# A change to a kernel

A Trainium2 kernel in raw Bass. Each change is traced through the code before it is run; then its result is given, and at the end why.

## The inputs

From the reference program:

~~~python
D_MODEL = 1024
BATCH = 1
SEQ = 1024
DEPTH = 1
GRID_W = 64
CTX_LEN = 256
HY_WIDTH = D_MODEL // 4
NA_HEAD_DIM = 64
NA_WIDTH = D_MODEL // 2
NA_HEADS = NA_WIDTH // NA_HEAD_DIM
LRU_WIDTH = D_MODEL // 4
LRU_BLOCKS = 4
MIX_WIDTH = HY_WIDTH + NA_WIDTH + LRU_WIDTH
IN_WIDTH = 3 * HY_WIDTH + 3 * NA_WIDTH + 2 * LRU_WIDTH
HY_ORDER = 2
HY_SHORT_CONV = 3
HY_BANDS = 16
HY_EMB = 2 * HY_BANDS + 1
HY_FILTER_HIDDEN = 64
HY_FAST_DECAY = 0.3
HY_SLOW_DECAY = 1.5
HY_DECAY_TARGET = 1e-2
NA_WIN_ROWS = 8
NA_WIN_COLS = 16
NA_COL_BLOCK = 16
NA_KEY_COLS = 32
LRU_CONV = 4
LRU_C = 8.0
D_FF = -(-8 * D_MODEL // (3 * 256)) * 256
RMS_EPS = 1e-6
NEG_INF = -1e30
kernel_name = 'hybrid_hyena_natten_rglru_diffusion_block'
~~~

The reference program's inputs, by name, type and shape:

~~~text
x: float32 [1, 1024, 1024]
c: float32 [1, 1024]
ctx: float32 [1, 256, 1024]
c_ctx: float32 [1024]
ada_w: float32 [1, 1024, 6144]
ada_b: float32 [1, 6144]
g_mix_pre: float32 [1, 1024]
g_mix_post: float32 [1, 1024]
g_ffn_pre: float32 [1, 1024]
g_ffn_post: float32 [1, 1024]
w_in: float32 [1, 1024, 2816]
w_out: float32 [1, 1024, 1024]
hy_conv_w: float32 [1, 3, 768]
hy_conv_b: float32 [1, 768]
hy_f_w1: float32 [1, 33, 64]
hy_f_b1: float32 [1, 64]
hy_f_w2: float32 [1, 64, 64]
hy_f_b2: float32 [1, 64]
hy_f_w3: float32 [1, 64, 1024]
hy_f_freq: float32 [1, 2, 64]
hy_bias: float32 [1, 2, 256]
na_rpb: float32 [1, 8, 15, 31]
lru_conv_w: float32 [1, 4, 256]
lru_conv_b: float32 [1, 256]
lru_wa: float32 [1, 2, 4, 64, 64]
lru_ba: float32 [1, 2, 256]
lru_wi: float32 [1, 2, 4, 64, 64]
lru_bi: float32 [1, 2, 256]
lru_lam: float32 [1, 2, 256]
ffn_w_gu: float32 [1, 1024, 5632]
ffn_w_down: float32 [1, 2816, 1024]
~~~

## The kernel

This version passes the check below. Parts that the changes do not touch are left out, as marked.

~~~python
import math
from contextlib import ExitStack
import numpy as np
import concourse.bass as bass
from concourse import mybir
F32 = mybir.dt.float32
F32R = mybir.dt.float32r
ALU = mybir.AluOpType
ACT = mybir.ActivationFunctionType
AX = mybir.AxisListType.X
ds = bass.ds
P = 128
D = 1024
SEQ = 1024
CTX = 256
KT = D // P
HALF = 512
GRID_W = 64
# ... lines 19 to 24 left out
FT = FF // P
ALL = CTX + SEQ
NEG = -1e30
EPS = 1e-6
# ... lines 29 to 31 left out
J_OUT, J_PRE = 0, 16
# ... lines 33 to 42 left out
TURNS = ((0, 2), (2, 6), (6, 10))
RESTS_POOL = ((0, 1, 2), (0, 1, 2), (0, 2))
# ... lines 45 to 51 stand in the diff
def lat_jobs():
    out = [(fi, *THIRDS[c]) for c in range(3) for fi in range(2)]
# ... lines 54 to 57 left out
FIRST = [min(j for j, job in enumerate(JOBS) if job[0] == fi) for fi in range(len(FEATS))]
LAST = [max(j for j, job in enumerate(JOBS) if job[0] == fi) for fi in range(len(FEATS))]
# ... lines 60 to 94 left out
    for rb, kind, _ in TABLES:
# ... lines 96 to 125 left out
    for kind, (rb, cols, local_first) in enumerate(TABLES):
# ... lines 127 to 129 left out
BLOCKS_Q = blocks()
# ... lines 131 to 135 left out
def program(nc, A, out):
    ctx = ExitStack()
    with ctx:
        base = 16512
        def at(name, off, shape, dt=F32):
            return nc.alloc_sbuf_tensor_at(name, [P] + list(shape), dt, offset=base + off)
        def sem(name):
            return ctx.enter_context(nc.semaphore(name))
        P_HY, P_Q, P_KV, P_XG, H_, S_, SM = 24576, 49152, 65536, 116736, 124928, 157696, 206848
        arena = nc.alloc_sbuf_tensor("arena", [P, 212832 // 4], F32)
        raw = at("raw", 0, [2, D])
        w_hi = at("w_hi", 8192, [2, D], F32R)
        w_lo = at("w_lo", 16384, [2, D], F32R)
# ... lines 149 to 183 left out
        dec = at("dec", S_ + 40960, [KT, HY])
        xin = [at(f"xin{r}", a, [D]) for r, a in enumerate((90112, 94208, 98304, 102400, 114688, 118784))]
        late_tiles = [at("late0", H_ + 30720, [2, ALL]), at("late1", H_ + 71680, [2, ALL])]
        def xin_all(n):
            return late_tiles[n - 8][:, :, 6 * P:10 * P] if n >= 8 else xin[n % 6][:].rearrange("p (a c) -> p a c", a=2)
# ... lines 189 to 195 stand in the diff
        l_i = [at("l_i0", P_KV + 5120, [ALL]), at("l_i1", V_ + 15360, [ALL])]
        l_a = [at("l_a0", P_KV + 10240, [ALL]), at("l_a1", P_Q, [ALL])]
# ... lines 198 to 202 left out
        fx = at("fx", P_HY, [90, HY])
# ... lines 204 to 214 left out
        tb = [at("tb0", S_ + 36864, [T_COLS]), at("tb1", V_, [T_COLS])]
        vtm = at("vtm", S_, [4, 18, P])
        ada1 = at("ada1x", V_ + 10752, [2, D])
        pr = at("pr", P_KV + 40960, [2, 2, 640])
        pT = at("pT", P_HY + 8192, [2, 2, 5, P])
        zpad = at("zpad", H_ + 26624, [BIAS_R * BIAS_C])
        x1h = [at("x1a", S_, [KT, HALF]), at("x1b", S_ + 16384, [KT, HALF])]
        yo = [at("yo0", H_, [KT, HALF]), at("yo1", P_KV + 16384, [KT, HALF])]
# ... lines 223 to 243 stand in the diff
        u1 = at("u1", S_ + 32768, [KT, HALF])
        sq1 = at("sq1", P_KV, [KT, HALF])
        T_OFF = (40960, 57344, 73728, 24576, 90112)
        t_hi = [at(f"t_hi{r}", a, [4, HALF], F32R) for r, a in enumerate(T_OFF)]
        t_lo = [at(f"t_lo{r}", a + 8192, [4, HALF], F32R) for r, a in enumerate(T_OFF)]
        tsum = at("tsum", 106496, [2, 4, HALF])
        st1 = at("st1", S_, [2, HALF])
        st2 = at("st2", S_ + 4096, [2, HALF])
        whi = [at(f"whi{r}", S_ + 8192 + 2048 * r if r < 4 else S_, [HALF], F32R) for r in range(NP)]
# ... lines 253 to 259 left out
        c22 = at("c22", S_ + 2048, [HALF])
        th0 = at("th0", H_ + 12288, [HALF])
        th1 = at("th1", H_ + 14336, [HALF])
        ab = [at("ab0", H_ + 16384, [HALF]), at("ab1", H_ + 18432, [HALF])]
        a0f = at("a0f", H_ + 20480, [2, HALF])
# ... lines 265 to 271 stand in the diff
            n = -(-n // 32) * 32
            t = at(name, so[0], shape)
# ... lines 274 to 276 left out
        ident = small("ident", [P])
        ones = small("ones", [P])
# ... lines 279 to 289 left out
        gffn = small("gffn", [KT])
        dsh = small("dsh", [4])
        ssq = small("ssq", [10])
        rx = small("rx", [10])
# ... lines 294 to 296 left out
        var4 = small("var4", [4])
        vcol = small("vcol", [4])
        rcol = small("rcol", [4])
        rstd4 = small("rstd4", [4])
# ... lines 301 to 303 left out
        ps = ctx.enter_context(nc.psum_tensor("ps", [P, 8, 512], F32))
        raw_ld = [sem("raw_ld0"), sem("raw_ld1")]
        hi_done, lo_done, job_done, acc_free = sem("hi_done"), sem("lo_done"), sem("job_done"), sem("acc_free")
# ... lines 307 to 319 left out
        f1_ps, f1_cp, f1_ev, p_ok, v_ok, i2_ps, tab_ld = [sem(n) for n in ("f1_ps", "f1_cp", "f1_ev", "p_ok", "v_ok", "i2_ps", "tab_ld")]
# ... lines 321 to 324 left out
        dchain = sem("dchain")
        achain = sem("achain")
        cols_ps, cols_ok = sem("cols_ps"), sem("cols_ok")
        silt_ok, sil_ok, silp_ok = sem("silt_ok"), sem("sil_ok"), sem("silp_ok")
        f_ps, f_arg, f_sin = sem("f_ps"), sem("f_arg"), sem("f_sin")
        k_ps, k_abs, k_eo, k_fix, kc_ok = [sem(n) for n in ("k_ps", "k_abs", "k_eo", "k_fix", "kc_ok")]
        amix_ok = sem("amix_ok")
        x_sq, x_rs, x_sqrt, x_n, x_tp, x_mod, x_hi, x_lo = [sem("x_" + n) for n in ("sq", "rs", "sqrt", "n", "tp", "mod", "hi", "lo")]
        lw_ld, l_conv, l_gp, l_gate, l_dve, l_act, l_done, lam_a, lam_d = [
            sem(n) for n in ("lw_ld", "l_conv", "l_gp", "l_gate", "l_dve", "l_act", "l_done", "lam_a", "lam_d")]
        c_ok, c_tp, c_ev, z_ok, z_tp, z_ev = [sem(n) for n in ("c_ok", "c_tp", "c_ev", "z_ok", "z_tp", "z_ev")]
        mask_ld, rz_ok, rz_ld, rp_ld, rs_ld, v_tp, v_ev, kl_ok, t_ok, qk_done, mx_ok, exp_ok, t_done, pt_a, pv_done, ot_free, modp, tz_ok = [
            sem(n) for n in ("mask_ld", "rz_ok", "rz_ld", "rp_ld", "rs_ld", "v_tp", "v_ev", "kl_ok", "t_ok", "qk_done",
                             "mx_ok", "exp_ok", "t_done", "pt_a", "pv_done", "ot_free", "modp", "tz_ok")]
        g_ld = [sem("g_ld0"), sem("g_ld1")]
# ... lines 340 to 349 stand in the diff
        pc_ld, PC_LD0 = g_ld, 256
        a_out, A_OUT0 = lraw_ld, 176
# ... lines 352 to 354 left out
        cg_out, CG_OUT0 = ada_ld, 256
        p1_ps, P1_PS0 = ljob, 54
        p1_ev, P1_EV0 = lhi, 22
# ... lines 358 to 362 left out
        x1_out, X1_OUT0 = par_ld, 272
        x1_ld, X1_LD0 = flt_ld, 32
# ... lines 365 to 368 left out
        m_ev, M_EV0 = c_ok, 6
        gate_ok, GATE_OK0 = c_ev, 6
        a_ok, A_OK0 = tz_ok, 2
        a0_hi, A0_HI0 = e_hi, 8
        a0_lo, A0_LO0 = e_lod, 3
        a1_hi, A1_HI0 = l_gate, 24
        a1_lo, A1_LO0 = x_lod, 8
        y0_ps, Y0_PS0 = i2_ps, 8
        y0_d, Y0_D0 = l_done, 4
        y0_a, Y0_A0 = l_act, 10
        p1_d = nc.dram_tensor("p1_d", (FT, P, HALF), F32, kind="Internal").ap()
# ... lines 380 to 387 stand in the diff
        w_gu = A["ffn_w_gu"][0].rearrange("(k p) n -> p k n", p=P)
        w_dn = A["ffn_w_down"][0].rearrange("(k p) n -> p k n", p=P)
# ... lines 390 to 405 left out
        HS = [slice(0, HALF), slice(HALF, SEQ)]
# ... lines 407 to 409 left out
        def lat_pieces(j):
# ... lines 411 to 424 left out
            row, end = max(a - CTX, 0) // GRID_W, (z - CTX) // GRID_W
            while row < end:
                g, r = row // 4, row % 4
                n = min(4 - r, end - row)
                x0 = CTX + row * GRID_W - a
# ... lines 430 to 436 stand in the diff
            bank = ps[:, 4 + g % 4, :]
            if g < 16:
# ... lines 439 to 454 left out
        def _(sp):
# ... lines 456 to 472 left out
            sp.dma_start(ones[:], A["ones"]).then_inc(par_ld, 16)
            def raw_dma(b, J, src, nk=KT, first=False):
                if not first:
                    sp.wait_ge(lo_done, J - 1)
                sp.dma_start(raw[:, b, 0:nk * P].rearrange("p (k n) -> p k n", n=P), src).then_inc(raw_ld[b], 16)
            def phase(J0, pairs, src, begin=1):
                with sp.Fori(begin, pairs) as i:
                    for b in range(2):
                        raw_dma(b, i * 2 + (J0 + b), src(i, b))
            def pair0(J0, src):
# ... lines 483 to 489 stand in the diff
                sp.dma_start(dst[:, q, :].rearrange("p (k n) -> p k n", n=P), src).then_inc(landed[q], 16)
            def lat_raw(fi):
# ... lines 492 to 494 left out
                sp.dma_start(raw[:, fi % 2, :].rearrange("p (k n) -> p k n", n=P), w_in[:, :, f * P:(f + 1) * P]).then_inc(lraw_ld[fi % 2], 16)
            sp.dma_start(hrow[0:1, :], A["hy_bias"].rearrange("a o c -> a (o c)")).then_inc(par_ld, 16)
            def k_raw(n):
                if n >= 2:
                    sp.wait_ge(klo, n - 1)
                sp.dma_start(raw[:, n % 2, :], A["ktab"][:, n * SEQ:(n + 1) * SEQ]).then_inc(kraw_ld[n % 2], 16)
# ... lines 501 to 566 left out
            def fft_filter(o):
                for j in range(RAD):
                    dst = kf1[:, j] if o else kf0[0][:, j] if j < 6 else kf0[1][:, j - 6]
# ... lines 570 to 615 left out
            for q in range(4):
                sp.dma_start(xr2[0][:, q, :], x_tok[q * P:(q + 1) * P, :]).then_inc(xr_ld, 16)
            phase(J_OUT, 4, src_o, 2)
            pair0(J_OUT + 8, src_o)
            sp.wait_ge(m_lo, 15)
            for q in range(4):
                sp.dma_start(xr2[1][:, q, :], x_tok[(4 + q) * P:(5 + q) * P, :]).then_inc(xr_ld, 16)
            phase(J_OUT + 8, 4, src_o)
            def gate_dma(f):
# ... lines 625 to 631 stand in the diff
            def cg_store(f):
                sp.wait_ge(c_eva, C_EVA0 + f + 1)
                sp.dma_start(cg_d[f], st2[:, f % 2, :]).then_inc(cg_out[f % 2], 16)
# ... lines 635 to 658 left out
            def act0_dma(i):
                if i >= 2:
                    sp.wait_ge(a0_lo, A0_LO0 + i - 1)
                sp.wait_ge(a_out[0], A_OUT0 + 16 * (i + 1))
                sp.dma_start(a0f[:, i % 2, :], act_d[0, i]).then_inc(a0_ld[i % 2], 16)
            def act1_dma(i):
                if i < 4:
                    sp.wait_ge(a_ok, A_OK0 + 2 * FT)
                else:
                    sp.wait_ge(a1_lo, A1_LO0 + i - 3)
                sp.wait_ge(a_out[1], A_OUT0 + 16 * (i + 1))
                sp.dma_start(a1f[:, i % 4, :], act_d[1, i]).then_inc(a1_ld[i % 4], 16)
            gate_dma(0)
            gate_dma(1)
            sp.wait_ge(n_x1, KT)
            sp.dma_start(x1_d, x1h[0][:].rearrange("p k n -> p (k n)")).then_inc(x1_out, 16)
            for f in range(FT):
                if f >= 2:
# ... lines 677 to 684 stand in the diff
            cg_store(FT - 2)
# ... lines 686 to 688 left out
            for u in range(FT):
                if 1 <= u < FT - 1:
                    first_dma(u + 1)
                if u + 2 < FT:
# ... lines 693 to 698 stand in the diff
                    act0_dma(2)
                act_store(u, 0)
# ... lines 701 to 730 stand in the diff
                act.wait_ge(raw_ld[b], half * 16 + 16)
                if not isinstance(J, int) or J >= 2:
                    act.wait_ge(job_done, J - 1)
                act.activation(w_hi[:, b, :], raw[:, b, :], ACT.Copy).then_inc(hi_done, 1)
# ... lines 735 to 737 left out
            def mean_square(n):
                place = SQUARES.index(n)
# ... lines 740 to 800 left out
            def head_of(J):
                split(J, J // 2, J % 2)
# ... lines 803 to 966 left out
            for g in VALUES_ACT:
                act.wait_ge(v_tp, g + 1)
                dst, src = value_tiles(g)
                act.activation(dst, src, ACT.Copy).then_inc(v_ev, 1)
            for n in range(33):
                if n < 32:
                    kind = BLOCKS_Q[n % 8][2]
                    L = BLOCKS_Q[n % 8][3] + CTX
                    for e in range(2):
# ... lines 976 to 978 left out
                        if n == e == 0:
                            act.wait_ge(z_tp, 1)
                            dst, src = mixed_channels(0)
# ... lines 982 to 1009 left out
            def root(N):
                act.wait_ge(n_var, N + 1)
                act.activation(vcol[:], vcol[:], ACT.Sqrt).then_inc(n_sqrt, 1)
# ... lines 1013 to 1016 left out
            def x1_squares(h, ks):
                dst = sq1 if h else x1sq
# ... lines 1019 to 1066 left out
            def gate_silu(u, h):
# ... lines 1068 to 1072 left out
                else:
                    act.wait_ge(m_ev, M_EV0 + 6 * u + 6)
# ... lines 1075 to 1077 left out
            def act0_head(i):
                act.wait_ge(a0_ld[i % 2], A0_LD0 + 16 * (i // 2 + 1))
                if i >= 2:
                    act.wait_ge(job_done, J_DN + i - 1)
                act.activation(a0h[:, i % 2, :], a0f[:, i % 2, :], ACT.Copy).then_inc(a0_hi, 1)
            def act1_head(i):
                act.wait_ge(a1_ld[i % 4], A1_LD0 + 16 * (i // 4 + 1))
# ... lines 1085 to 1094 stand in the diff
                if f == 8:
                    input_sums(0)
                if f >= 19:
                    for r in ((0, 1, 2), (3,), (4,))[f - 19]:
# ... lines 1099 to 1106 stand in the diff
                else:
                    act0_head(0)
                    act0_head(1)
                gate_silu(u, 1)
            for i in range(FT + 1):
                if 0 < i < FT:
                    head_of(J_DN + i + 1)
                    if i + 1 < FT:
# ... lines 1115 to 1154 stand in the diff
                pool.wait_ge(hi_done, i * 2 + (J0 + b + 1))
                pool.tensor_tensor(w_lo[:, b, :], raw[:, b, :], w_hi[:, b, :].bitcast(F32), ALU.subtract).then_inc(lo_done, 1)
            pool.memset(zpad[0:HEADS, :], 0.0).then_inc(rz_ok, 1)
            pool.memset(silp[:], 0.0).then_inc(silp_ok, 1)
            def rest_of(J):
                rest(0, J - J % 2, J % 2)
# ... lines 1161 to 1259 left out
            for f in range(FT):
                rest_of(J_PRE + f)
# ... lines 1262 to 1264 left out
            for u in range(FT):
                if u:
                    for r in range(NP):
# ... lines 1268 to 1275 stand in the diff
                def __init__(self):
                    self.n, self.i, self.per = 0, None, 0
                def __call__(self, ins):
                    ins.then_inc(dchain, 1)
                    self.n += 1
                    dve.wait_ge(dchain, self.n if self.i is None else self.i * self.per + self.n)
# ... lines 1282 to 1678 left out
            for g in VALUES_DVE:
                dve.wait_ge(v_tp, g + 1)
                dst, src = value_tiles(g)
# ... lines 1682 to 1684 left out
            for n in range(34):
                if n < 32:
# ... lines 1687 to 1691 left out
                    for e in range(2):
                        dve.wait_ge(t_ok, 12 * hp + 2 * kind + e + 1)
                        dve.tensor_tensor_reduce(out=pr[:, n % 2, e, 0:L + CTX], in0=s_flat(e, kind), in1=tb[e][:, at0:at0 + L + CTX],
                                                 scale=-1.0, scalar=3.0e38, op0=ALU.add, op1=ALU.min,
                                                 accum_out=amin[:, n % 2, e:e + 1]).then_inc(mx_ok, 1)
                    if n == 0:
                        dve.wait_ge(z_tp, 2)
                        dst, src = mixed_channels(1)
# ... lines 1700 to 1717 left out
            def add_square(v, k, acc, tmp):
                link(dve.tensor_tensor(acc[:] if k == 0 else tmp[:], v, v, ALU.mult))
                if k:
                    link(dve.tensor_tensor(acc[:], acc[:], tmp[:], ALU.add))
            def variance_of(N):
                dve.wait_ge(n_ps, N + 1)
                dve.tensor_scalar(vcol[:], ps[:, SUM_BANK[N], 0:4], 1.0 / D, EPS, ALU.mult, ALU.add).then_inc(n_var, 1)
            def inverse_root(N):
                dve.wait_ge(n_sqrt, N + 1)
                dve.reciprocal(rcol[:], vcol[:]).then_inc(n_rc, 1)
                dve.wait_ge(n_rb, N_RB0 + N + 1)
            def rstd_of(N):
                variance_of(N)
                inverse_root(N)
            def add_mixed(h, k):
                T = KT * h + k
                link(dve.scalar_tensor_tensor(a_f[:], yo[h][:, k, :], gmix[:, k:k + 1], rstd[2 * h], ALU.mult, ALU.mult))
# ... lines 1735 to 1741 stand in the diff
                    dve.wait_ge(n_sq, KT * h + k + 1)
                    link(dve.tensor_tensor(nrm[:], src[:, 0, :] if k == 1 else nrm[:], src[:, k, :], ALU.add))
            def ffn_input(k):
                dve.scalar_tensor_tensor(u0[:, k, :], x1h[0][:, k, :], affn[:, k:k + 1], rstd[1], ALU.mult, ALU.mult).then_inc(n_h, 1)
            def ffn_rest(k):
                dve.wait_ge(n_h, k + 1)
                dve.wait_ge(n_hh, k + 1)
                dve.scalar_tensor_tensor(hb_lo[:, k, :], u0[:, k, :], mod[:, 24 + k, 0:1], hb_hi[:, k, :].bitcast(F32),
                                         ALU.add, ALU.subtract).then_inc(n_hl, 1)
# ... lines 1751 to 1753 left out
            dve.nop().then_inc(n_sum, 1)
# ... lines 1755 to 1849 left out
            for u in range(FT):
# ... lines 1851 to 1877 left out
                dve.tensor_tensor(c12[:], x, ps[:, base + 2, :], ALU.add).then_inc(m_ev, 1)
# ... lines 1879 to 1882 left out
            for i in range(FT + 1):
                if i and i + 1 < FT:
                    dve.wait_ge(a0_hi, A0_HI0 + i + 2)
                    dve.tensor_tensor(a0l[:, (i + 1) % 2, :], a0f[:, (i + 1) % 2, :], a0h[:, (i + 1) % 2, :].bitcast(F32),
                                      ALU.subtract).then_inc(a0_lo, 1)
# ... lines 1888 to 1935 stand in the diff
                pe.wait_ge(hi_done, J + 1)
                for i_, k in enumerate(order or range(nk)):
                    if ready:
                        ready(k)
                    for n, x in enumerate(rhs(k)):
                        pe.matmul(dst, w_hi[:, b, k * P:(k + 1) * P], x, start=start and i_ == 0 and n == 0, stop=False)
                if between:
                    between()
                pe.wait_ge(lo_done, J + 1)
                for k in range(nk):
                    ins = pe.matmul(dst, w_lo[:, b, k * P:(k + 1) * P], rhs(k)[0], start=False, stop=stop and k == nk - 1)
                ins.then_inc(job_done, 1)
                return ins
# ... lines 1949 to 2087 left out
            def lat_job(j, between=None):
                fi, a, z = JOBS[j]
                b = fi % 2
                dst = ps[:, j % 2, 0:z - a]
# ... lines 2092 to 2178 left out
            def scores(n):
# ... lines 2180 to 2186 left out
                for i, (q_, k_) in enumerate(((qh[b], kh[b]), (qh[b], kl[b]), (ql[b], kh[b]))):
                    for part in range(2):
                        for e in range(2):
                            hh = slice(64 * e, 64 * e + 64)
                            if part == 0:
                                rhs = k_[hh, CTX + 256 * rb:CTX + 256 * rb + KROWS * GRID_W].rearrange("p (g k) -> p g k", g=3)[:, :, 4 * BLOCK_COLS[cb]:4 * (BLOCK_COLS[cb] + w)]
                                dst = ps[:, 2 * e, 512 - L:512] if local_first else ps[:, 2 * e + 1, 0:L]
                            else:
                                rhs = k_[hh, 0:CTX]
                                dst = ps[:, 2 * e + 1, 0:CTX] if local_first else ps[:, 2 * e, 512 - CTX:512]
# ... lines 2197 to 2224 left out
            def turn(u):
                b, kind = u % 2, BLOCKS_Q[u % 8][2]
# ... lines 2227 to 2276 left out
            def sum_over_features(N, acc):
                pe.wait_ge(n_sum, N + 1)
                for q in range(4):
                    ins = pe.matmul(ps[:, SUM_BANK[N], q:q + 1], acc[:, q * P:(q + 1) * P], ones[:, 0:1], start=True, stop=True)
                ins.then_inc(n_ps, 1)
            def spread_root(N):
                pe.wait_ge(n_rc, N_RC0 + N + 1)
                for q in range(4):
                    ins = pe.matmul(ps[:, ROOT_BANK[N], q * P:(q + 1) * P], rcol[:, q:q + 1].broadcast_to([P, P]), ident[:], start=True, stop=True)
                ins.then_inc(n_rb, 1)
# ... lines 2287 to 2325 left out
            def first_half(f, s):
                b, J, dst = f % 2, J_PRE + f, ps[:, 4 * s + f % 2, :]
# ... lines 2328 to 2357 left out
            def pair_product(u, r):
                dst = ps[:, 2 + 3 * (u % 2) + (0, 1, 2, 0, 2)[r], :]
# ... lines 2360 to 2363 left out
                if u == 1 and r == 0:
                    pe.wait_ge(c_eva, C_EVA0 + FT)
                    pe.wait_ge(n_var, 4)
                if r >= 3:
                    pe.wait_ge(m_ev, M_EV0 + 6 * u + (2 if r == 3 else 4))
                pe.wait_ge(wh_ok, WH_OK0 + NP * u + r + 1)
                for j in range(4):
                    if u == 0:
                        pe.wait_ge(tl_ok, TL_OK0 + NP * j + r + 1)
                    for x in (t_hi[r], t_lo[r]):
                        pe.matmul(dst, whi[r][:, j * P:(j + 1) * P], x[:, j, :], start=j == 0 and x is t_hi[r], stop=False)
                pe.wait_ge(wl_ok, WL_OK0 + NP * u + r + 1)
# ... lines 2376 to 2474 stand in the diff
        'lru_lam', 'ffn_w_gu', 'ffn_w_down']
def kernel(**inputs):
# ... lines 2477 to 2488 left out
~~~

## The check

Each version is built for the chip and then run in the instruction-level simulator with its race detector on. The run must end, and the outputs must be finite and agree with the reference within bounds. A version can fail by a data race, a semaphore race, a deadlock, NaN or inf, wrong values, a read of memory that it has not written, or a refusal by the build. The simulator fills memory that was never written with NaN and refuses most reads of bytes that still belong to an earlier tile.

## Change 1, to the kernel above

~~~diff
--- before.py
+++ after.py
@@ -45,7 +45,9 @@
 J_DN = J_PRE + FT
 J_D2 = J_DN + FT
 NP = 5
-M_LAST = (2, 3, 0, 1, 4, 5, 6, 7)
+LATE = 4
+TURN_UNIT = 3
+PIECES = (("a", 0), ("a", 1), ("b", 0), ("b", 1), ("b", 2), ("b", 3), ("a", 2), ("a", 3), ("g", 0))
 FEATS = (18, 19, 20, 21) + tuple(range(6)) + tuple(range(10, 18)) + tuple(range(6, 10))
 THIRDS = ((0, 448), (448, 896), (896, ALL))
 HALVES = ((CTX, CTX + HALF), (CTX + HALF, ALL))
@@ -189,7 +191,6 @@
         def xin_cols(n, k):
             return xin_all(n)[:, k // 4, (k % 4) * P:(k % 4 + 1) * P]
         xstat = [at(f"xstat{r}", a, [D]) for r, a in enumerate((S_ + 32768, S_ + 36864, H_ + 12288))]
-        xres = at("xres", S_ + 32768, [2, D])
         V_ = P_KV + 20480
         l_u = [at("l_u0", V_, [ALL]), at("l_u1", V_ + 5120, [ALL])]
         l_r = [at("l_r0", P_KV, [ALL]), at("l_r1", V_ + 10240, [ALL])]
@@ -223,21 +224,20 @@
         hm_hi = [at(f"hm_hi{k}", P_KV + 2048 * k, [HALF], F32R) for k in range(KT)]
         hm_lo = [at(f"hm_lo{k}", 81920 + 2048 * k if k < 2 else H_ + 14336 + 2048 * k, [HALF], F32R) for k in range(KT)]
         xr2 = [at("xr2", P_HY + 8192, [4, D]), at("xr3", P_HY + 24576, [4, D])]
-        yd = at("yd", S_ + 32768, [KT, HALF])
+        yd = at("yd", S_ + 32768, [4, D])
         hb3_hi = at("hb3_hi", S_ + 32768, [KT, HALF], F32R)
         hb3_lo = at("hb3_lo", P_KV + 32768, [KT, HALF], F32R)
         ysq = at("ysq", S_ + 16384, [HALF])
         yacc = at("yacc", S_ + 18432, [HALF])
         x1sq = at("x1sq", H_ + 16384, [KT, HALF])
-        ost = at("ost", S_ + 32768, [4, D])
-        x1t = at("x1t", H_, [4, D])
-        yta = at("yta", H_ + 16384, [4, HALF])
-        ydg = at("ydg", H_ + 24576, [2, HALF])
+        grow = at("grow", S_ + 4096, [D])
+        x1t0 = [at("x1t0", S_ + 8192, [2, D]), at("x1t1", H_ + 8192, [2, D])]
         a_hi = at("a_hi", P_HY, [FT, HALF], F32R)
         a_lo = at("a_lo", P_HY + 45056, [FT, HALF], F32R)
         F0 = P_HY + 90112
-        g_t = at("g_t", F0, [HALF])
-        sq = at("sq", F0, [2, HALF])
+        wl_hi = [at(f"wl_hi{n}", P_HY + 4096 * n, [D], F32R) for n in range(LATE)]
+        wl_lo = [at(f"wl_lo{n}", P_HY + 45056 + 4096 * n, [D], F32R) for n in range(LATE)]
+        sq = at("sq", F0, [D])
         a_f = at("a_f", F0 + 4096, [HALF])
         nrm = at("nrm", F0 + 8192, [HALF])
         u0 = at("u0", P_HY, [KT, HALF])
@@ -265,7 +265,6 @@
         a0h = at("a0h", H_ + 24576, [2, HALF], F32R)
         a0l = at("a0l", H_ + 28672, [2, HALF], F32R)
         a1f = at("a1f", H_, [4, HALF])
-        sqf = at("sqf", H_ + 28672, [HALF])
         so = [SM]
         def small(name, shape):
             n = 4 * int(np.prod(shape))
@@ -340,10 +339,11 @@
         rpad = nc.dram_tensor("rpad", (HEADS, BIAS_R, BIAS_C), F32, kind="Internal").ap()
         rskew = nc.dram_tensor("rskew", (HEADS, 16, BIAS_R, 32), F32, kind="Internal").ap()
         m_ld, n_sum, y_sq = sem("m_ld"), sem("n_sum"), sem("y_sq")
-        m_hi, m_lo, xr_ld, t_ev, n_sq, n_ps, n_var, n_sqrt, n_fin, n_tp, n_x1, n_h, n_hh, n_hl, t_tp, y_add = [
-            sem(n) for n in ("m_hi", "m_lo", "xr_ld", "t_ev", "n_sq", "n_ps", "n_var", "n_sqrt", "n_fin",
-                             "n_tp", "n_x1", "n_h", "n_hh", "n_hl", "t_tp", "y_add")]
-        dn_free = sem("dn_free")
+        m_hi, m_lo, xr_ld, t_ev, n_sq, n_ps, n_var, n_sqrt, n_tp, n_x1, n_h, n_hh, n_hl, t_tp = [
+            sem(n) for n in ("m_hi", "m_lo", "xr_ld", "t_ev", "n_sq", "n_ps", "n_var", "n_sqrt",
+                             "n_tp", "n_x1", "n_h", "n_hh", "n_hl", "t_tp")]
+        xp_ld = [sem("xp_ld0"), sem("xp_ld1")]
+        xt_out = [sem("xt_out0"), sem("xt_out1")]
         n_rc, N_RC0 = f1_ps, 8
         n_rb, N_RB0 = f1_cp, 8
         raw2_ld, RAW2_LD0 = kspec_ld, 128
@@ -380,8 +380,9 @@
         cg_d = nc.dram_tensor("cg_d", (FT, P, HALF), F32, kind="Internal").ap()
         act_d = nc.dram_tensor("act_d", (2, FT, P, HALF), F32, kind="Internal").ap()
         x1_d = nc.dram_tensor("x1_d", (P, KT * HALF), F32, kind="Internal").ap()
+        x1t_d = nc.dram_tensor("x1t_d", (4, P, D), F32, kind="Internal").ap()
         late_ld = [sem("late_ld0"), sem("late_ld1")]
-        o_tp, o_ev, st_out = sem("o_tp"), sem("o_ev"), [sem("st_out0"), sem("st_out1")]
+        o_ev, st_out = sem("o_ev"), [sem("st_out0"), sem("st_out1")]
         block = ctx.enter_context(nc.Block())
         w_in = A["w_in"][0].rearrange("(k p) n -> p k n", p=P)
         w_out = A["w_out"][0].rearrange("(k p) n -> p k n", p=P)
@@ -430,7 +431,7 @@
                 out.append((lat[:, g, r:r + n, :], src[:, x0:x0 + n * GRID_W].rearrange("p (r c) -> p r c", c=GRID_W), 1.0))
                 row += n
             return out
-        SUM_BANK, ROOT_BANK = (6, 7, 6, 6, 0), (7, 6, 6, 6, 1)
+        SUM_BANK, ROOT_BANK = (6, 7, 6, 6), (7, 6, 6, 6)
         def turn_bank(T):
             return 2 + T % 4 if T < KT else (2, 3, 7)[(T - KT) % 3]
         def value_tiles(g):
@@ -483,7 +484,6 @@
                 for b in range(2):
                     raw_dma(b, J0 + b, src(0, b), first=J0 == 0)
             src_o = lambda i, b: w_out[:, :, ds((i * 2 + b) * P, P)]
-            src_d = lambda j: w_dn[:, j % 3 * KT:min(j % 3 * KT + KT, FT), j // 3 * P:(j // 3 + 1) * P]
             def ada_dma(dst, q, n, src, landed):
                 if n is not None:
                     sp.wait_ge(mod_rd, n)
@@ -625,7 +625,18 @@
                 raw_dma(f % 2, J_PRE + f, w_gu[:, :, f * P:(f + 1) * P])
             def rows_dma(i):
                 sp.wait_ge(lo_done, J_DN + i - 1)
-                sp.dma_start(raw[:, i % 2, :], w_dn[:, i, :]).then_inc(raw_ld[i % 2], 16)
+                sp.dma_start(raw[:, i % 2, :], w_dn[:, i % FT, :]).then_inc(raw_ld[i % 2], 16)
+            def piece_dma(q):
+                if q < 2:
+                    sp.wait_ge(lo_done, J_DN)
+                    sp.wait_ge(x1_out, X1_OUT0 + 16)
+                else:
+                    sp.wait_ge(xt_out[q % 2], 16)
+                sp.dma_start(raw[:, q % 2, :].rearrange("p (k n) -> p k n", n=P),
+                             x1_d.rearrange("p (k n) -> p k n", n=HALF)[:, :, q * P:(q + 1) * P]).then_inc(xp_ld[q % 2], 16)
+            def piece_store(q):
+                sp.wait_ge(t_ev, PIECES.index(("a", q)) + 1)
+                sp.dma_start(x1t_d[q], raw[:, q % 2, :]).then_inc(xt_out[q % 2], 16)
             def p1_store(f):
                 sp.wait_ge(p1_ev, P1_EV0 + f + 1)
                 sp.dma_start(p1_d[f], st1[:, f % 2, :]).then_inc(p1_out[f % 2], 16)
@@ -677,8 +688,6 @@
                     cg_store(f - 2)
                 if f + 2 < FT:
                     gate_dma(f + 2)
-                else:
-                    rows_dma(f + 2 - FT)
                 p1_store(f)
                 if f in (16, 18):
                     pair_dma((f - 16) // 2)
@@ -693,6 +702,13 @@
                     pair_dma(u + 2)
                 if u:
                     act_store(u - 1, 1)
+                if u in (1, 2, 7, 8):
+                    piece_dma((1, 2, 7, 8).index(u))
+                if u in (5, 6, 11, 12):
+                    piece_store((5, 6, 11, 12).index(u))
+                if u in (17, 18):
+                    sp.wait_ge(xt_out[u - 17], 32)
+                    rows_dma(u - 17)
                 if u in (2, 3):
                     act0_dma(u - 2)
                 if u == FT - 1:
@@ -701,30 +717,26 @@
             act_store(FT - 1, 1)
             act1_dma(0)
             act1_dma(1)
-            sp.wait_ge(x1_out, X1_OUT0 + 16)
-            for i in range(FT):
-                if i + 2 < FT:
-                    rows_dma(i + 2)
-                    if i + 3 < FT:
-                        act0_dma(i + 3)
-                    act1_dma(i + 2)
-                else:
-                    raw_dma(i % 2, J_DN + i + 2, src_d(i + 2 - FT))
-                if 3 <= i < 3 + KT:
-                    c = (i - 3) * HALF
-                    sp.dma_start(x1h[0][:, i - 3, :], x1_d[:, c:c + HALF]).then_inc(x1_ld, 16)
             def outputs(q):
                 sp.wait_ge(o_ev, q + 1)
-                sp.dma_start(out[0, q * P:(q + 1) * P, :], xres[:, q % 2, :]).then_inc(st_out[q % 2], 16)
-            for j in range(2, 24):
-                raw_dma(j % 2, J_D2 + j, src_d(j), FT - 2 * KT if j % 3 == 2 else KT)
-                if j in (11, 14, 17, 20):
-                    outputs((j - 11) // 3)
+                sp.dma_start(out[0, q * P:(q + 1) * P, :], yd[:, q, :]).then_inc(st_out[q % 2], 16)
+            for i in range(2 * FT - 2):
+                rows_dma(i + 2)
+                if i + 3 < FT:
+                    act0_dma(i + 3)
+                if i + 2 < FT:
+                    act1_dma(i + 2)
+                if 3 <= i < 7:
+                    q = i - 3
+                    sp.dma_start(x1t0[q // 2][:, q % 2, :], x1t_d[q]).then_inc(x1_ld, 16)
+                if FT + 5 <= i < FT + 9:
+                    outputs(i - FT - 5)
             for q in range(4):
-                sp.wait_ge(o_ev, 5 + q)
-                sp.dma_start(out[0, (4 + q) * P:(5 + q) * P, :], ost[:, q, :]).then_inc(st_out[q % 2], 16)
+                for h in range(2):
+                    sp.wait_ge(o_ev, 5 + 2 * q + h)
+                    sp.dma_start(out[0, (4 + q) * P:(5 + q) * P, HS[h]], yd[:, q, HS[h]]).then_inc(st_out[h], 16)
             for b in range(2):
-                sp.wait_ge(st_out[b], 64)
+                sp.wait_ge(st_out[b], 96)
         @block.scalar
         def _(act):
             def split(J, half, b):
@@ -1085,10 +1097,23 @@
                 if i == 0:
                     act.wait_ge(prod, PROD0 + NP * FT)
                 act.activation(a_hi[:, i, :], a1f[:, i % 4, :], ACT.Copy).then_inc(a1_hi, 1)
+            def turned(n):
+                kind, q = PIECES[n]
+                src = ps[:, 0:2, :].rearrange("p a b -> p (a b)")
+                act.wait_ge(t_tp, n + 1)
+                if kind == "a":
+                    act.activation(raw[:, q % 2, :], src, ACT.Copy).then_inc(t_ev, 1)
+                elif kind == "b":
+                    act.activation(x1h[1][:, :, q * P:(q + 1) * P], src.rearrange("p (k n) -> p k n", n=P), ACT.Copy).then_inc(t_ev, 1)
+                else:
+                    for r in range(2):
+                        act.wait_ge(cg_out[r], CG_OUT0 + 16 * FT // 2)
+                    act.activation(grow[:], src, ACT.Copy).then_inc(t_ev, 1)
             chain = {2: lambda: root(2), 3: lambda: x1_squares(1, range(4)), 4: lambda: x1_squares(1, range(4, 8)),
                      6: lambda: root(3), 9: lambda: input_sums(1), 11: lambda: input_sums(2), 13: lambda: input_sums(3)}
             for f in range(FT):
-                head_of(J_PRE + f + 1)
+                if f + 1 < FT:
+                    head_of(J_PRE + f + 1)
                 if f in chain:
                     chain[f]()
                 first_copy(f)
@@ -1099,8 +1124,10 @@
                         pair_head(0, r)
             for u in range(FT):
                 gate_silu(u, 0)
-                if u == 0:
-                    head_of(J_DN + 1)
+                if 0 <= u - TURN_UNIT < len(PIECES):
+                    turned(u - TURN_UNIT)
+                if u >= FT - 2:
+                    head_of(J_DN + u - (FT - 2))
                 if u + 1 < FT:
                     for r in range(NP):
                         pair_head(u + 1, r)
@@ -1115,40 +1142,44 @@
                         act0_head(i + 1)
                 if i:
                     act1_head(i - 1)
-            for n, m in enumerate(M_LAST[1::2]):
-                if n < 3:
-                    act.wait_ge(y0_ps, Y0_PS0 + 2 * n + 2)
+            for q in (1, 3):
+                if q < 3:
+                    act.wait_ge(y0_ps, Y0_PS0 + q + 1)
                 else:
                     act.wait_ge(job_done, J_DN + FT)
-                act.activation(yd[:, m, :], ps[:, m, :], ACT.Copy).then_inc(y0_a, 1)
-            def x1_columns(q):
-                act.wait_ge(t_tp, q + 1)
-                act.activation(x1t[:, q, :], ps[:, 4 + 2 * (q % 2):6 + 2 * (q % 2), :].rearrange("p a b -> p (a b)"), ACT.Copy).then_inc(t_ev, 1)
-            def down_out(k):
-                act.wait_ge(job_done, J_D2 + 3 * k + 3)
-                if k >= 3:
-                    act.wait_ge(y_add, k - 2)
-                act.activation(sq[:, k % 2, :] if k else sqf[:], ps[:, 2 + k % 2, :], ACT.Square).then_inc(y_sq, 1)
-                if k >= 2:
-                    act.wait_ge(t_tp, 4 + k - 1)
-                act.activation(ydg[:, k % 2, :], ps[:, 2 + k % 2, :], ACT.Copy, scale=gffn[:, k:k + 1]).then_inc(dn_free, 1)
+                act.activation(yd[:, q, :], ps[:, 2 * q:2 * q + 2, :].rearrange("p a b -> p (a b)"), ACT.Copy).then_inc(y0_a, 1)
+            def row_squares(q):
+                if q % 2 == 0:
+                    act.wait_ge(y0_d, Y0_D0 + q // 2 + 1)
+                else:
+                    act.wait_ge(y0_a, Y0_A0 + q // 2 + 1)
+                if q:
+                    act.wait_ge(y_sq, q)
+                act.activation(sq[:], yd[:, q, :], ACT.Square, accum_out=ssq[:, q:q + 1]).then_inc(y_sq, 1)
+            def late_head(i):
+                J, n = J_DN + i, i - (2 * FT - LATE)
+                act.wait_ge(raw_ld[J % 2], 16 * (J // 2) + 16)
+                act.wait_ge(job_done, J_D2 + 2 * n + 2)
+                act.activation(wl_hi[n][:], raw[:, J % 2, :], ACT.Copy).then_inc(hi_done, 1)
             act.activation(arec[:, 0, :], ones[:, 0:2], ACT.Sqrt)
-            act.wait_ge(a1_lo, A1_LO0 + FT)
-            for j in range(23):
-                head_of(J_D2 + j + 1)
-                if j == 0:
-                    x1_columns(0)
-                    x1_columns(1)
-                if j % 3 == 0 and j:
-                    down_out(j // 3 - 1)
+            for j in range(1, FT - LATE):
+                head_of(J_D2 + j)
+                if j in (1, 2):
+                    row_squares(2 * j - 2)
+                    row_squares(2 * j - 1)
                 if j == 3:
-                    x1_columns(2)
-                    x1_columns(3)
-                if j == 4:
-                    root(4)
-            down_out(7)
-            act.wait_ge(n_var, 6)
-            act.activation(var4[:], var4[:], ACT.Sqrt).then_inc(n_sqrt, 1)
+                    act.wait_ge(n_var, 5)
+                    act.activation(var4[:], var4[:], ACT.Sqrt).then_inc(n_sqrt, 1)
+            for i in range(2 * FT - LATE, 2 * FT):
+                late_head(i)
+            for q in range(4):
+                for h in range(2):
+                    c = 2 * q + h
+                    act.wait_ge(y0_ps, Y0_PS0 + 3 + c + 1)
+                    act.wait_ge(y_sq, 4 + c)
+                    act.activation(sq[:, HS[h]], ps[:, c, :], ACT.Square, accum_out=rx[:, c:c + 1]).then_inc(y_sq, 1)
+                act.wait_ge(n_var, 6 + q)
+                act.activation(vcol[:, q:q + 1], vcol[:, q:q + 1], ACT.Sqrt).then_inc(n_sqrt, 1)
         @block.gpsimd
         def _(pool):
             def rest(i, J0, b):
@@ -1268,8 +1299,12 @@
                         pair_rest(u, r)
             rest_of(J_DN)
             rest_of(J_DN + 1)
-            for j in range(2, FT + 24):
+            for j in range(2, 2 * FT - LATE):
                 rest_of(J_DN + j)
+            for n in range(LATE):
+                J = J_DN + 2 * FT - LATE + n
+                pool.wait_ge(hi_done, J + 1)
+                pool.tensor_tensor(wl_lo[n][:], raw[:, J % 2, :], wl_hi[n][:].bitcast(F32), ALU.subtract).then_inc(lo_done, 1)
         @block.vector
         def _(dve):
             class Chain:
@@ -1735,7 +1770,7 @@
                 dve.wait_ge(n_tp, T + 1)
                 dve.tensor_tensor(x1h[h][:, k, :], a_f[:], ps[:, turn_bank(T), :], ALU.add).then_inc(n_x1, 1)
                 dve.wait_ge(n_x1, T + 1)
-            rstd = [ps[:, ROOT_BANK[N], :] for N in range(5)]
+            rstd = [ps[:, ROOT_BANK[N], :] for N in range(4)]
             def square_sums(h, ks):
                 src = sq1 if h else x1sq
                 for k in ks:
@@ -1888,48 +1923,33 @@
                 if i:
                     dve.wait_ge(a1_hi, A1_HI0 + i)
                     dve.tensor_tensor(a_lo[:, i - 1, :], a1f[:, (i - 1) % 4, :], a_hi[:, i - 1, :].bitcast(F32), ALU.subtract).then_inc(a1_lo, 1)
-            for n, m in enumerate(M_LAST[0::2]):
-                dve.wait_ge(y0_ps, Y0_PS0 + 2 * n + 1)
-                dve.tensor_scalar(yd[:, m, :], ps[:, m, :], 1.0, None, ALU.mult).then_inc(y0_d, 1)
-            dve.wait_ge(y0_a, Y0_A0 + 4)
-            dve.wait_ge(y0_d, Y0_D0 + 4)
-            for k in range(KT):
-                add_square(yd[:, k, :], k, nrm, a_f)
-            dve.nop().then_inc(n_sum, 1)
-            variance_of(4)
-            inverse_root(4)
-            dve.wait_ge(x1_ld, X1_LD0 + 16 * KT)
-            for k in range(KT):
-                link(dve.scalar_tensor_tensor(a_f[:], yd[:, k, :], gffn[:, k:k + 1], rstd[4], ALU.mult, ALU.mult))
-                link(dve.tensor_tensor(x1h[0][:, k, :], a_f[:], x1h[0][:, k, :], ALU.add))
-            dve.nop().then_inc(n_fin, 1)
-            for k in range(1, KT - 1):
-                dve.wait_ge(y_sq, k + 1)
-                link(dve.tensor_tensor(nrm[:], sqf[:] if k == 1 else nrm[:], sq[:, k % 2, :], ALU.add))
-                dve.nop().then_inc(y_add, 1)
-                if k == 4:
-                    dve.wait_ge(t_tp, 8)
-                    for q in range(4):
-                        dve.tensor_copy(yta[:, q, :], ps[:, 4 + q, :]).then_inc(t_ev, 1)
-                if k < 5:
-                    q = k - 1
-                    dve.wait_ge(o_tp, q + 1)
-                    if q >= 2:
-                        dve.wait_ge(st_out[q % 2], 16)
-                    dve.tensor_copy(xres[:, q % 2, :], ps[:, 0:2, :].rearrange("p a b -> p (a b)")).then_inc(o_ev, 1)
-            dve.nop().then_inc(n_sum, 1)
-            dve.wait_ge(n_ps, 6)
-            dve.tensor_scalar(var4[:].rearrange("p (c b) -> p b c", b=2), ps[:, 0:2, 0:2], 1.0 / D, EPS, ALU.mult, ALU.add).then_inc(n_var, 1)
+            for q in (0, 2):
+                dve.wait_ge(y0_ps, Y0_PS0 + q + 1)
+                dve.tensor_copy(yd[:, q, :], ps[:, 2 * q:2 * q + 2, :].rearrange("p a b -> p (a b)")).then_inc(y0_d, 1)
+            dve.wait_ge(y_sq, 4)
+            dve.tensor_scalar(var4[:], ssq[:, 0:4], 1.0 / D, EPS, ALU.mult, ALU.add).then_inc(n_var, 1)
+            dve.wait_ge(n_sqrt, 5)
+            link(dve.reciprocal(rstd4[:], var4[:]))
+            dve.wait_ge(x1_ld, X1_LD0 + 64)
+            dve.wait_ge(t_ev, len(PIECES))
+            for q in range(4):
+                link(dve.scalar_tensor_tensor(yd[:, q, :], yd[:, q, :], rstd4[:, q:q + 1], grow[:], ALU.mult, ALU.mult))
+                dve.tensor_tensor(yd[:, q, :], yd[:, q, :], x1t0[q // 2][:, q % 2, :], ALU.add).then_inc(o_ev, 1)
             for b in range(2):
                 dve.wait_ge(st_out[b], 32)
-            dve.wait_ge(t_ev, 8)
-            dve.wait_ge(n_sqrt, 6)
-            link(dve.reciprocal(rstd4[:], var4[:]))
-            dve.wait_ge(t_tp, 4 + KT)
             for q in range(4):
-                dve.scalar_tensor_tensor(ost[:, q, 0:HALF], yta[:, q, :], rstd4[:, q:q + 1], x1t[:, q, 0:HALF], ALU.mult, ALU.add)
-                dve.scalar_tensor_tensor(ost[:, q, HALF:D], ps[:, 4 + q, :], rstd4[:, q:q + 1], x1t[:, q, HALF:D],
-                                         ALU.mult, ALU.add).then_inc(o_ev, 1)
+                for h in range(2):
+                    dve.wait_ge(y0_ps, Y0_PS0 + 3 + 2 * q + h + 1)
+                    link(dve.tensor_tensor(yd[:, q, HS[h]], ps[:, 2 * q + h, :], grow[:, HS[h]], ALU.mult))
+                dve.wait_ge(y_sq, 4 + 2 * q + 2)
+                link(dve.tensor_tensor(vcol[:, q:q + 1], rx[:, 2 * q:2 * q + 1], rx[:, 2 * q + 1:2 * q + 2], ALU.add))
+                dve.tensor_scalar(vcol[:, q:q + 1], vcol[:, q:q + 1], 1.0 / D, EPS, ALU.mult, ALU.add).then_inc(n_var, 1)
+                dve.wait_ge(n_sqrt, 6 + q)
+                link(dve.reciprocal(rcol[:, q:q + 1], vcol[:, q:q + 1]))
+                for h in range(2):
+                    y = yd[:, q, HS[h]].rearrange("p (k n) -> p k n", n=P)
+                    dve.scalar_tensor_tensor(y, y, rcol[:, q:q + 1], x1h[1][:, 4 * h:4 * h + 4, q * P:(q + 1) * P],
+                                             ALU.mult, ALU.add).then_inc(o_ev, 1)
         @block.tensor
         def _(pe):
             def product(J, b, dst, rhs, nk=KT, start=True, stop=True, between=None, ready=None, order=None):
@@ -2376,99 +2396,95 @@
                 for j in range(4):
                     ins = pe.matmul(dst, wlo[r][:, j * P:(j + 1) * P], t_hi[r][:, j, :], start=False, stop=j == 3)
                 ins.then_inc(prod, 1)
+            def turn_residual(n):
+                kind, q = PIECES[n]
+                if n:
+                    pe.wait_ge(t_ev, n)
+                else:
+                    pe.wait_ge(p1_ev, P1_EV0 + FT)
+                    pe.wait_ge(n_x1, 2 * KT)
+                if kind == "a":
+                    pe.wait_ge(xp_ld[q % 2], 16 * (q // 2 + 1))
+                for k in range(KT):
+                    dst = ps[:, k // 4, (k % 4) * P:(k % 4 + 1) * P]
+                    if kind == "g":
+                        ins = pe.matmul(dst, gffn[:, k:k + 1].broadcast_to([P, P]), ident[:], start=True, stop=True)
+                    else:
+                        src = raw[:, q % 2, k * P:(k + 1) * P] if kind == "a" else x1h[1][:, k, q * P:(q + 1) * P]
+                        ins = pe.transpose(dst, src, ident[:])
+                ins.then_inc(t_tp, 1)
             for u in range(FT):
+                if 0 <= u - TURN_UNIT < len(PIECES):
+                    turn_residual(u - TURN_UNIT)
                 for r in range(NP):
                     pair_product(u, r)
-            for i in range(FT):
-                J, b = J_DN + i, i % 2
-                pe.wait_ge(hi_done, J + 1)
-                pe.wait_ge(a0_lo, A0_LO0 + i + 1)
-                def head(m):
-                    if i == 0 and m == 0:
-                        pe.wait_ge(p1_ev, P1_EV0 + FT)
-                    if i == 0 and m == 2:
-                        pe.wait_ge(m_ev, M_EV0 + 6 * (FT - 1))
-                    if i == 0 and m == 5:
-                        pe.wait_ge(m_ev, M_EV0 + 6 * FT)
-                    for x in (a0h, a0l):
-                        pe.matmul(ps[:, m, :], w_hi[:, b, m * P:(m + 1) * P], x[:, b, :], start=i == 0 and x is a0h, stop=False)
-                def tail(m):
-                    return pe.matmul(ps[:, m, :], w_lo[:, b, m * P:(m + 1) * P], a0h[:, b, :], start=False, stop=i == FT - 1)
-                if i < FT - 1:
-                    for m in range(KT):
-                        head(m)
-                    pe.wait_ge(lo_done, J + 1)
-                    for m in range(KT):
-                        ins = tail(m)
+            def bank_free(i, c):
+                if i == 0 and c == 0:
+                    pe.wait_ge(t_ev, len(PIECES))
+                if i == 0 and c == 2:
+                    pe.wait_ge(m_ev, M_EV0 + 6 * (FT - 1))
+                if i == 0 and c == 5:
+                    pe.wait_ge(m_ev, M_EV0 + 6 * FT)
+                if i == FT and c % 4 == 0:
+                    pe.wait_ge(y0_d, Y0_D0 + c // 4 + 1)
+                if i == FT and c % 4 == 2:
+                    pe.wait_ge(y0_a, Y0_A0 + c // 4 + 1)
+            def tokens(i, x, q):
+                qs = slice(q * P, (q + 1) * P)
+                return (a0h, a0l)[x][:, i % 2, qs] if i < FT else (a_hi, a_lo)[x][:, i - FT, qs]
+            def weights(i, x):
+                n = i - (2 * FT - LATE)
+                return (wl_hi, wl_lo)[x][n][:] if n >= 0 else (w_hi, w_lo)[x][:, i % 2, :]
+            def row_product(i, c, ax, wx):
+                if ax == 0 and wx == 0:
+                    bank_free(i, c)
+                return pe.matmul(ps[:, c, :], tokens(i, ax, c // 2), weights(i, wx)[:, HS[c % 2]],
+                                 start=i % FT == 0 and ax == 0 and wx == 0, stop=i % FT == FT - 1 and wx == 1)
+            def row_ready(i):
+                pe.wait_ge(hi_done, J_DN + i + 1)
+                if i < FT:
+                    pe.wait_ge(a0_hi, A0_HI0 + i + 1)
                 else:
-                    pe.wait_ge(lo_done, J + 1)
-                    for m in M_LAST:
-                        head(m)
-                        ins = tail(m)
-                        if m != M_LAST[-1]:
-                            ins.then_inc(y0_ps, 1)
+                    pe.wait_ge(a1_hi, A1_HI0 + i - FT + 1)
+            def rest_ready(i):
+                if i < FT:
+                    pe.wait_ge(a0_lo, A0_LO0 + i + 1)
+                else:
+                    pe.wait_ge(a1_lo, A1_LO0 + i - FT + 1)
+            def row(i):
+                row_ready(i)
+                for c in range(8):
+                    row_product(i, c, 0, 0)
+                rest_ready(i)
+                for c in range(8):
+                    row_product(i, c, 1, 0)
+                pe.wait_ge(lo_done, J_DN + i + 1)
+                for c in range(8):
+                    ins = row_product(i, c, 0, 1)
                 ins.then_inc(job_done, 1)
-            def output_turns(q):
-                for k in range(KT):
-                    ins = pe.transpose(ps[:, k // 4, (k % 4) * P:(k % 4 + 1) * P],
-                                       x1h[0][:, k, q * P:(q + 1) * P], ident[:])
-                ins.then_inc(o_tp, 1)
-            def down_job(k, c):
-                nk = KT if c < 2 else FT - 2 * KT
-                if c == 0:
-                    if k < 2:
-                        pe.wait_ge(y0_a if k else y0_d, (Y0_A0 if k else Y0_D0) + 1)
-                    else:
-                        pe.wait_ge(dn_free, k - 1)
-                if k == 0:
-                    pe.wait_ge(a1_lo, A1_LO0 + c * KT + nk)
-                product(J_D2 + 3 * k + c, (3 * k + c) % 2, ps[:, 2 + k % 2, :],
-                        lambda i: (a_hi[:, c * KT + i, :], a_lo[:, c * KT + i, :]), nk, start=c == 0, stop=c == 2)
-            def x1_columns(q):
-                for k in range(KT):
-                    ins = pe.transpose(ps[:, 4 + 2 * (q % 2) + k // 4, (k % 4) * P:(k % 4 + 1) * P],
-                                       x1h[1][:, k, q * P:(q + 1) * P], ident[:])
-                ins.then_inc(t_tp, 1)
-            def down_columns(k):
-                pe.wait_ge(dn_free, k + 1)
-                for q in range(4):
-                    ins = pe.transpose(ps[:, 4 + q, (k % 4) * P:(k % 4 + 1) * P], ydg[:, k % 2, q * P:(q + 1) * P], ident[:])
-                ins.then_inc(t_tp, 1)
-            for k in range(KT):
-                for c in range(3):
-                    down_job(k, c)
-                    if k == 0 and c == 0:
-                        pe.wait_ge(y0_a, Y0_A0 + 4)
-                        pe.wait_ge(y0_d, Y0_D0 + 4)
-                        x1_columns(0)
-                        x1_columns(1)
-                    if k == 1 and c == 0:
-                        sum_over_features(4, nrm)
-                    if k == 1 and c == 1:
-                        spread_root(4)
-                if k == 0:
-                    pe.wait_ge(t_ev, 2)
-                    x1_columns(2)
-                    x1_columns(3)
-                else:
-                    pe.wait_ge(t_ev, 4 if k < 5 else 8)
-                    down_columns(k - 1)
-                if k == 2:
-                    pe.wait_ge(n_fin, 1)
-                if 2 <= k < 6:
-                    if k > 2:
-                        pe.wait_ge(o_ev, k - 2)
-                    output_turns(k - 2)
-            pe.wait_ge(n_sum, 6)
-            for half in range(2):
-                for last in range(2):
-                    if last and half == 0:
-                        pe.wait_ge(y_sq, KT)
-                    for q in (2 * half, 2 * half + 1):
-                        src = sq[:, (KT - 1) % 2, q * P:(q + 1) * P] if last else nrm[:, q * P:(q + 1) * P]
-                        ins = pe.matmul(ps[:, q % 2, q // 2:q // 2 + 1], src, ones[:, 0:1], start=not last, stop=last == 1)
-            ins.then_inc(n_ps, 1)
-            down_columns(KT - 1)
+            for i in range(FT - 1):
+                row(i)
+            row_ready(FT - 1)
+            rest_ready(FT - 1)
+            pe.wait_ge(lo_done, J_DN + FT)
+            for q in range(4):
+                for c in (2 * q, 2 * q + 1):
+                    for ax, wx in ((0, 0), (1, 0), (0, 1)):
+                        ins = row_product(FT - 1, c, ax, wx)
+                ins.then_inc(y0_ps if q < 3 else job_done, 1)
+            for i in range(FT, 2 * FT - LATE):
+                row(i)
+            for c in range(8):
+                for i in range(2 * FT - LATE, 2 * FT):
+                    if c == 0:
+                        row_ready(i)
+                        rest_ready(i)
+                    for ax in range(2):
+                        row_product(i, c, ax, 0)
+                    if c == 0:
+                        pe.wait_ge(lo_done, J_DN + i + 1)
+                    ins = row_product(i, c, 0, 1)
+                ins.then_inc(y0_ps, 1)
 _INS = ['x', 'c', 'ctx', 'c_ctx', 'ada_w', 'ada_b', 'g_mix_pre', 'g_mix_post', 'g_ffn_pre', 'g_ffn_post',
         'w_in', 'w_out', 'hy_conv_w', 'hy_conv_b', 'hy_f_w1', 'hy_f_b1', 'hy_f_w2', 'hy_f_b2', 'hy_f_w3',
         'hy_f_freq', 'hy_bias', 'na_rpb', 'lru_conv_w', 'lru_conv_b', 'lru_wa', 'lru_ba', 'lru_wi', 'lru_bi',
~~~

### Trace

1. Hunks in order, with FT = 2816/128 = 22, J_PRE = 16, J_DN = 38, J_D2 = 60.
- Constants: `LATE`, `TURN_UNIT`, `PIECES` replace `M_LAST`.
- Tiles: `xres`, `ost`, `x1t`, `yta`, `ydg`, `g_t`, `sqf` go. `yd` becomes [4, D] and `sq` [D]. `grow`, `x1t0`, `wl_hi`, `wl_lo` are new.
- Semaphores: `n_fin`, `y_add`, `dn_free`, `o_tp` go, `xp_ld[2]` and `xt_out[2]` come. DRAM `x1t_d` is new. Bank lists are shortened and `src_d` goes.
- SP: `piece_dma` and `piece_store` work through `raw`. `rows_dma` 0 and 1 move to u = 17, 18. The tail loop and stores are new.
- ACT: `turned`, moved heads, `row_squares`, `late_head`, final squares from banks 0 to 7.
- Pool: late rests.
- DVE: token-major epilogues.
- PE: `turn_residual` in banks 0 and 1, token-major down product in banks 0 to 7.

2. Can a piece load overwrite `raw` under a reader?
- q = 0, 1 wait `lo_done` 38, which covers the rests of J = 36 and 37. Each rest waited `hi_done`, so the heads are done too. `x1_out` covers `x1_d`.
- PE waits `xp_ld` 16, later 32. ACT rewrites `raw` after `t_tp` n+1.
- Stores wait `t_ev` 1, 2, 7, 8. Loads q = 2, 3 wait `xt_out` 16.
- `rows_dma(0)` and `rows_dma(1)` follow `xt_out` 32, which also precedes the reloads from `x1t_d`. Every reuse has its wait.

3. Is there a cycle in the u loop?
- Piece n is turned by PE at the start of u = 3+n and copied by ACT in the same u.
- n = 0 needs the load that SP issued at u = 1. n = 6 (u = 9) needs the load of u = 7, which needs the store of u = 5, which needs ACT at u = 3.
- The store at u = 12 needs `t_ev` 8 from ACT at u = 10.
- PE's `t_ev` n comes from ACT's previous trip. All dependencies point backwards.

4. Banks 0 and 1. `pair_product` uses `2 + 3 * (u % 2) + ...`, which is banks 2 to 7. The first turn waits `p1_ev` +22 and later turns wait `t_ev` n. `bank_free(0, 0)` waits `t_ev` 9. PE and ACT alternate on these banks.

5. Head and rest counts.
- ACT issues heads up to 37 in the f loop, 38 and 39 at u = 20, 21, then 40 to 60 in the i loop, 61 to 77 in the j loop, and late heads 78 to 81.
- SP issues rows 0 to 43, which is J = 38 to 81. Pool issues 38 to 77 plus four late rests.
- `late_head` waits `raw_ld` `16 * (J // 2) + 16`, the same count as `split`.
- `rows_dma(42)` waits `lo_done` 79, given by the late rest n = 0. The three streams agree.

6. Aliases.
- `wl_hi[n]` at P_HY + 4096n covers `a_hi` rows 2n and 2n+1. Row FT+2n+1 brings `job_done` to 60+2n+2, exactly the wait in `late_head`. `wl_lo` follows through `hi_done`. The late rows read `a_hi` 18 to 21, outside rows 0 to 7.
- `grow` takes the 4096 bytes of `st2` after `cg_out` 256+176, which is eleven stores per semaphore.
- `x1t0[0]` covers `whi[0..3]` and `x1t0[1]` covers `th0` and `th1`. The first load follows `lo_done` 42, which follows the head of J = 41 and so `job_done` 40. Row 0 had waited `m_ev` +132 by then, and for `th1`, which is used after that, SP had waited `a_ok` +44 in `act1_dma(0)`.
- The tiles of lines 253 to 259 and the writer of `gffn` are left out.

7. First half epilogue.
- Row 21 gives `y0_ps` +1, +2, +3 and then `job_done` 60. DVE copies banks 0-1 and 4-5, ACT copies banks 2-3 and 6-7, so no bank is shared.
- At i = 22 PE waits `y0_d` +1, `y0_a` +1, `y0_d` +2, `y0_a` +2 for c = 0, 2, 4, 6.
- `row_squares` waits for the writer of each `yd[:, q, :]`, and DVE rewrites `yd` only after `y_sq` 4.
- `n_var` and `n_sqrt` stand at 4 after N = 0 to 3, so the waits for 5 and later 6+q fit. `x1_ld` +64 is four loads.
- `outputs(0)` at i = 27 needs ACT's root at j = 3, behind the head of J = 63, whose row 25 SP issued at i = 23. This half holds.

8. Values and operands.
- `tokens` is a [128, 128] float32r stationary operand, and the moving operand has 512 columns, one bank. `start` falls on the first product of each bank per half.
- The "g" piece gives `ps[t, 128k+n] = gffn[n, k]`, which is feature order.
- A "b" piece stores token t, features 128k+n, at `x1h[1][t, k, qP+n]`. The last line reads it back in that layout.
- Each DVE instruction has at most one PSUM input. `st_out` reaches 32 + 64 = 96. No wrong value shows.

9. Second half epilogue: are the two readers of bank c kept apart?
- PE increments `y0_ps` once after each bank c, giving 12 for c = 0 and 19 for c = 7.
- ACT runs `act.wait_ge(y0_ps, Y0_PS0 + 3 + c + 1)`, `act.wait_ge(y_sq, 4 + c)`, then the Square of `ps[:, c, :]`. `y_sq` is ACT's own counter.
- DVE runs `dve.wait_ge(y0_ps, Y0_PS0 + 3 + 2 * q + h + 1)`, then `dve.tensor_tensor(yd[:, q, HS[h]], ps[:, 2 * q + h, :], grow[:, HS[h]], ALU.mult)`.
- For c = 0 both engines are released by the same value, 12. DVE's `y_sq` wait for 6 comes after both of its PSUM reads.
- ACT's last wait on DVE was `n_var` 5, long before, and its `n_var` 6 wait comes after its own reads. `link` only uses `dchain`.
- For q = 1, DVE has waited `n_sqrt` 6, which ACT gives just before it squares bank 2, so both go to bank 2 together again. Banks 6 and 7 repeat this.
- Both accesses span 128 partitions and 512 columns. The Trainium skill, "PSUM — Partial Sum Buffer", states that two different engines on one bank and quadrant at once raise a collision error, a ScalarE read against a VectorE read included, and that readers then mostly get wrong data.
- Nothing orders these two reads. In the removed code the Square and the scaled copy of the down bank were both on ACT.

10. Weighing. The counts, aliases and cycles of steps 2 to 8 close on printed lines, so neither a refusal nor a hang is expected before the tail. The fault is in step 9: unordered ACT and DVE reads of the same PSUM bank, missing an order on every schedule and first met at bank 0 when `y0_ps` reaches 12. A pass remains possible only if the detector lets two reads of one bank go, on which the Trainium skill does not say. The forecast is a data race in the form of a PSUM bank conflict.

Verdict before the run: it fails with a data race (chance of passing: 24 in 100).

### Result

The version failed with a data race.

~~~text
PsumBankConflict: PSUM bank conflict (core 0): Activation READ(ps) and the earlier DVE READ(ps) both use PSUM bank 0, partitions 0-31, and nothing orders them: the earlier instruction is DVE instruction #1186 and engine Activation is only synchronized with DVE instructions through #1185.
Prior Instruction I-6592 : DVE TensorTensor wait:S[i2_ps]>=12 out=[dt.float32@yd_164_set:[[4096, 128], [1, 512]]] in=[dt.float32@ps_set:[[4096, 128], [1, 512]], dt.float32@grow_170_set:[[1024, 128], [1, 512]]] op=AluOpType.mult  update:S[dchain]++1
Current Instruction I-3281 : ACT Activation wait:S[y_sq]>=4 out=[dt.float32@sq_183_set:[[1024, 128], [1, 512]], dt.float32@rx_246_set:[[10, 128], [1, 1]]] in=[dt.float32@ps_set:[[4096, 128], [1, 512]], 0, 1, 0] func=ActivationFunctionType.Square  update:S[y_sq]++1
~~~

## Trying a fix

Step 9 found it. `i2_ps` is `y0_ps`: `>=12` is DVE's `tensor_tensor` on bank 0, and `y_sq>=4` is ACT's Square for c = 0. The repair makes DVE wait for `y_sq` 4 + c + 1 before reading each bank c, covering all eight banks.

~~~diff
--- before.py
+++ after.py
@@ -1941,6 +1941,6 @@
                 for h in range(2):
                     dve.wait_ge(y0_ps, Y0_PS0 + 3 + 2 * q + h + 1)
+                    dve.wait_ge(y_sq, 4 + 2 * q + h + 1)
                     link(dve.tensor_tensor(yd[:, q, HS[h]], ps[:, 2 * q + h, :], grow[:, HS[h]], ALU.mult))
-                dve.wait_ge(y_sq, 4 + 2 * q + 2)
                 link(dve.tensor_tensor(vcol[:, q:q + 1], rx[:, 2 * q:2 * q + 1], rx[:, 2 * q + 1:2 * q + 2], ALU.add))
                 dve.tensor_scalar(vcol[:, q:q + 1], vcol[:, q:q + 1], 1.0 / D, EPS, ALU.mult, ALU.add).then_inc(n_var, 1)
~~~

`y_sq` stands at 4 after the row squares, so 5 + c marks the Square of bank c as finished; the h = 1 wait still covers both `rx` columns. ACT's squares of 2q and 2q+1 precede its `n_var` 6+q wait, so no cycle arises. ACT's next increment follows its own `y_sq` wait, so the count does not race. The remaining risk is a second fault, such as an alias with left-out tiles, which the stop at bank 0 hid. Chance of passing: 85 in 100.

The patched version passed the check.

The run confirms that DVE's added `y_sq` waits give the detector an order on every bank of the second half, and that the check finds no second fault behind the stop; the patched version was not run on a chip. The patch cures the fault. It gives up the overlap of DVE's multiply with ACT's Square on one bank, which the rule forbids. DVE's `y0_ps` wait in that loop is now redundant but harmless.

## Why change 1 failed

The rule that decides the case comes from the Trainium skill, "PSUM — Partial Sum Buffer": two engines may not access one bank and quadrant at once, read against read included. A chip raises the collision error when the reads overlap, and the readers mostly get wrong data. Before the change, the Square and the scaled copy of a down bank both stood in ACT's own queue, so no second engine read it.

The trace in hindsight. Step 9 decided it and holds. Among the counts, heads and rests 38 to 81, `cg_out` 432 and `st_out` 96 recompute. The first run settles the doubt of step 10: the detector refuses two unordered reads of one bank. The repeats on later banks were not reached in the failing run; the patched version orders those banks too. Steps 3 to 6 leaned on left-out lines (DVE's u loop, the instruction that increments `p1_ev`, part of the tile list), and step 7 inferred `n_var` and `n_sqrt` at 4; the patched version keeps that code and passed. Step 10 therefore overstates when it says that steps 2 to 8 close on printed lines.

To carry over. When a change lets two engines access the same PSUM bank and quadrant, two reads included, check that a chain of waits puts one access after the other has completed; waiting on the same TensorE semaphore does not order the two against each other.
